# A change to a kernel

A Trainium2 kernel in Tile for eight cores. Each change is traced through the code before it is run; then its result is given, and at the end why.

## The inputs

From the reference program:

~~~python
D_MODEL = 2048
BATCH = 1
SEQ = 256
DEPTH = 2
RMS_EPS = 1e-6
GLA_WIDTH = D_MODEL // 2
GLA_HEADS = 4
GLA_KEY_WIDTH = GLA_WIDTH // 2
GLA_DK = GLA_KEY_WIDTH // GLA_HEADS
GLA_DV = GLA_WIDTH // GLA_HEADS
GLA_GATE_RANK = 16
GLA_GATE_TAU = 16.0
GLA_CHUNK = 64
GLA_SPLITS = (GLA_KEY_WIDTH, GLA_KEY_WIDTH, GLA_WIDTH, GLA_WIDTH, GLA_GATE_RANK)
GLA_COLS = sum(GLA_SPLITS)
RWKV_WIDTH = D_MODEL - GLA_WIDTH
RWKV_HEAD = 64
RWKV_HEADS = RWKV_WIDTH // RWKV_HEAD
RWKV_DECAY_LORA = max(32, int(round(1.8 * RWKV_WIDTH ** 0.5 / 32)) * 32)
RWKV_AAA_LORA = max(32, int(round(1.8 * RWKV_WIDTH ** 0.5 / 32)) * 32)
RWKV_GATE_LORA = max(32, int(round(0.6 * RWKV_WIDTH ** 0.8 / 32)) * 32)
RWKV_SPLITS = (RWKV_WIDTH, RWKV_WIDTH, RWKV_WIDTH, RWKV_DECAY_LORA, RWKV_AAA_LORA, RWKV_GATE_LORA)
RWKV_COLS = sum(RWKV_SPLITS)
RWKV_LN_EPS = RWKV_HEAD * 1e-5
MIX_IN_COLS = GLA_COLS + RWKV_COLS
MOBA_HEADS = 16
MOBA_HD = D_MODEL // MOBA_HEADS
MOBA_BLOCK = 256
~~~

The reference program's inputs, by name, type and shape, before any split over the cores:

~~~text
x: bfloat16 [1, 256, 2048]
norm_mix: bfloat16 [2, 2048]
norm_ffn: bfloat16 [2, 2048]
norm_final: bfloat16 [2048]
mix_in_w: bfloat16 [1, 2048, 6448]
gla_gate_w2: bfloat16 [1, 16, 512]
gla_gate_b: bfloat16 [1, 512]
gla_norm: bfloat16 [1, 256]
rwkv_mu: bfloat16 [1, 3360]
rwkv_w0: bfloat16 [1, 1024]
rwkv_w2: bfloat16 [1, 64, 1024]
rwkv_a0: bfloat16 [1, 1024]
rwkv_a2: bfloat16 [1, 64, 1024]
rwkv_g2: bfloat16 [1, 160, 1024]
rwkv_k_k: bfloat16 [1, 1024]
rwkv_k_a: bfloat16 [1, 1024]
rwkv_r_k: bfloat16 [1, 16, 64]
rwkv_ln_w: bfloat16 [1, 1024]
rwkv_ln_b: bfloat16 [1, 1024]
mix_out_w: bfloat16 [1, 2048, 2048]
attn_qkv_w: bfloat16 [1, 2048, 6144]
attn_out_w: bfloat16 [1, 2048, 2048]
ffn_gate_w: bfloat16 [2, 2048, 5632]
ffn_up_w: bfloat16 [2, 2048, 5632]
ffn_down_w: bfloat16 [2, 5632, 2048]
~~~

## The kernel

This version passes the check below. Parts that the changes do not touch are left out, as marked.

~~~python
import math
import numpy as np
from concourse import mybir
import concourse.bass as bass
AX = ("core_a", "core_b", "hbm")
BF = mybir.dt.bfloat16
F32 = mybir.dt.float32
U16 = mybir.dt.uint16
I32 = mybir.dt.int32
ACT = mybir.ActivationFunctionType
OP = mybir.AluOpType
XY = mybir.AxisListType
PE = mybir.EngineType.PE
G8 = [list(range(8))]
KAPPA = -0.6065306597126334
def input_shard_spec():
    col = (None, None, AX)
    return {
        "mix_in_w": col, "mix_out_w": col, "attn_out_w": col,
        "ffn_gate_w": col, "ffn_up_w": col, "ffn_down_w": (None, AX, None),
        "norm_ffn": (None, AX), "norm_final": (AX,),
        "rwkv_w0": (None, AX), "rwkv_a0": (None, AX), "rwkv_k_k": (None, AX), "rwkv_k_a": (None, AX),
        "rwkv_ln_w": (None, AX), "rwkv_ln_b": (None, AX), "rwkv_r_k": (None, AX, None),
        "rwkv_w2": col, "rwkv_a2": col, "rwkv_g2": col,
        "gla_gate_w2": (None, None, ("core_a", "core_b")), "gla_gate_b": (None, ("core_a", "core_b")),
        "gla_norm": (None, "hbm"),
    }
def const_tables():
    i = np.arange(128)
    eye = np.eye(128)
    st = (i[:, None] < i[None, :]).astype(np.float32)
    inc = (i[:, None] <= i[None, :]).astype(np.float32)
    lo = (i[:, None] > i[None, :]).astype(np.float32)
    def blk(b):
        return (i[:, None] // b == i[None, :] // b).astype(np.float32)
    lev = []
    for b in (8, 16, 32, 64):
        lev.append(blk(2 * b) * (1 - blk(b)) * st)
    cols = [eye, st, inc, st, inc, lo, blk(8)] + lev + [blk(64)]
    hm = np.stack([(i < 64), (i >= 64)], 1).astype(np.float32)
    ones = np.ones((128, 1), np.float32)
    cb = np.concatenate(cols + [hm, ones, ones], 1)
    t = i[:, None]
    s = np.arange(256)[None, :]
    D = (s - (t + 128)).astype(np.float32)
    M = np.where(D <= 0, 0.0, -1e30).astype(np.float32)
    cf = np.concatenate([np.minimum(D, 0.0), M, np.ones((128, 128), np.float32)], 1).astype(np.float32)
    sl = np.zeros((8, 2), np.float32)
    for c in range(8):
        for j in range(2):
            sl[c, j] = 2.0 ** (-8.0 * (2 * c + j + 1) / 16)
    return cb, cf, sl
C_I, C_M4, C_LO, C_B8, C_LEV, C_B64, C_HM, C_ONE = 0, 128, 640, 768, 896, 1408, 1536, 1538
def kernel(tc, ins, outs):
# ... lines 55 to 57 left out
    cb_d = nc.inline_tensor(cb_np.astype(ml_dtypes.bfloat16), name="ctab_bf")
    cf_d = nc.inline_tensor(cf_np, name="ctab_f32")
    sl_d = nc.inline_tensor(sl_np, name="ctab_slope")
    pid = nc.partition_id()
    V, S, T, GP = nc.vector, nc.scalar, nc.tensor, nc.gpsimd
    dma = nc.sync.dma_start
    NCB = cb_np.shape[1]
    with tc.sbuf_pool(name="wp", bufs=1) as wp, tc.sbuf_pool(name="sb", bufs=1) as sb, \
            tc.psum_pool(name="ps", bufs=8) as psp:
        def pt(name):
            return psp.tile([128, 512], F32, name=name, tag="b")
        def ptb(name):
            return psp.tile([128, 8, 128], BF, name=name, tag="b")
        def mm(out, lhsT, rhs, start=True, stop=True):
            T.matmul(out, lhsT, rhs, start=start, stop=stop)
        def rsqrt_mean(y, ss, n, eps, nm):
            t = sb.tile([128, 2], F32, name="nt_" + nm)
            V.tensor_scalar(t[:, 0:1], ss, 0.5 / n, 0.5 * eps, OP.mult, OP.add)
            V.tensor_scalar(y.bitcast(I32), t[:, 0:1].bitcast(I32), -0.5, 1597463007.0 - 2.0 ** 22, OP.mult, OP.add)
            for _ in range(2):
                V.scalar_tensor_tensor(t[:, 1:2], y, t[:, 0:1], y, OP.mult, OP.mult)
                V.scalar_tensor_tensor(y, t[:, 1:2], 1.5, y, OP.subtract, OP.mult)
        x_sb = sb.tile([128, 2, 2048], BF, name="x_sb", tag="t1")
        pr = sb.tile([35, 128], BF, name="pr")
        V.memset(pr[:], 0.0)
        dma(out=pr[0:16, :], in_=ins["norm_mix"][0, :].rearrange("(k p) -> k p", p=128))
        cb = sb.tile([128, NCB], BF, name="cb")
        dma(out=x_sb[:, 0, :], in_=ins["x"][0, 0:128, :])
        nc.scalar.dma_start(out=cb[:], in_=cb_d[:, :])
        wm = wp.tile([128, 16, 806], BF, name="wm", tag="w_a")
        for c in range(8):
            dma(out=wm[:, 2 * c:2 * c + 2, :], in_=ins["mix_in_w"][0, c * 256:(c + 1) * 256, :].rearrange("(k p) c -> p k c", p=128))
            if c == 1:
                dma(out=x_sb[:, 1, :], in_=ins["x"][0, 128:256, :])
        ident = cb[:, C_I:C_I + 128]
        q2 = nc.scalar.dma_start
        q2(out=pr[16:18, :], in_=ins["norm_mix"][1, bass.ds(pid * 256, 256)].rearrange("(k p) -> k p", p=128))
        q2(out=pr[18:22, :], in_=ins["norm_ffn"][:, :].rearrange("l (k p) -> (l k) p", p=128))
        q2(out=pr[22:25, :], in_=ins["rwkv_mu"][0, 0:3072].rearrange("(j c) -> j c", j=3)[:, bass.ds(pid * 128, 128)])
        q2(out=pr[25:27, :], in_=ins["rwkv_mu"][0, 3072:3328].rearrange("(k p) -> k p", p=128))
        q2(out=pr[27:28, :], in_=ins["rwkv_mu"][0:1, 3232:3360])
        for r_, nm in ((28, "rwkv_w0"), (29, "rwkv_a0"), (30, "rwkv_k_k"), (31, "rwkv_k_a"), (33, "gla_gate_b")):
            q2(out=pr[r_:r_ + 1, :], in_=ins[nm][0:1, :])
        q2(out=pr[32:33, :], in_=ins["rwkv_r_k"][0, :, :].rearrange("h n -> (h n)").unsqueeze(0))
        cf = sb.tile([128, 640], F32, name="cf")
        q2(out=cf[:], in_=cf_d[:, :])
        slo = sb.tile([128, 2], F32, name="slo")
        q2(out=slo[:], in_=sl_d[bass.ds(pid, 1), :].to_broadcast([128, 2]))
        fb = sb.tile([128, 640], BF, name="fb")
        q2(out=fb[:, 0:128], in_=ins["rwkv_ln_w"][0:1, :].to_broadcast([128, 128]))
        q2(out=fb[:, 128:256], in_=ins["rwkv_ln_b"][0:1, :].to_broadcast([128, 128]))
        q2(out=fb[:, 256:384], in_=ins["gla_norm"][0:1, :].to_broadcast([128, 128]))
        q2(out=fb[:, 384:640], in_=ins["norm_final"][:].unsqueeze(0).to_broadcast([128, 256]))
        lw2 = sb.tile([128, 5, 128], BF, name="lw2")
        GP.memset(lw2[:], 0.0)
        q2(out=lw2[0:64, 0, :], in_=ins["rwkv_w2"][0])
        q2(out=lw2[64:128, 1, :], in_=ins["rwkv_a2"][0])
        q2(out=lw2[:, 2, :], in_=ins["rwkv_g2"][0, 0:128, :])
        q2(out=lw2[96:128, 3, :], in_=ins["rwkv_g2"][0, 128:160, :])
        q2(out=lw2[0:16, 4, :], in_=ins["gla_gate_w2"][0])
        wmo = wp.tile([128, 16, 256], BF, name="wmo", tag="w_o")
        for c in range(2):
            dma(out=wmo[:, 8 * c:8 * c + 8, :], in_=ins["mix_out_w"][0, c * 1024:(c + 1) * 1024, :].rearrange("(k p) c -> p k c", p=128))
        wg, wu, wd = [None, None], [None, None], [None, None]
        def load_ffn(l):
            wg[l] = wp.tile([128, 16, 704], BF, name=f"wg{l}", tag="w_g")
            wu[l] = wp.tile([128, 16, 704], BF, name=f"wu{l}", tag="w_u")
            for c in range(8):
                dma(out=wg[l][:, 2 * c:2 * c + 2, :], in_=ins["ffn_gate_w"][l, c * 256:(c + 1) * 256, :].rearrange("(k p) c -> p k c", p=128))
                dma(out=wu[l][:, 2 * c:2 * c + 2, :], in_=ins["ffn_up_w"][l, c * 256:(c + 1) * 256, :].rearrange("(k p) c -> p k c", p=128))
            wd[l] = wp.tile([128, 6, 2048], BF, name=f"wd{l}", tag="w_a")
            for k in range(5):
                dma(out=wd[l][:, k, :], in_=ins["ffn_down_w"][l, k * 128:(k + 1) * 128, :])
            dma(out=wd[l][0:64, 5, :], in_=ins["ffn_down_w"][l, 640:704, :])
        load_ffn(0)
        psw = ptb("psw")
        T.transpose(psw[:, 0, 0:35], pr[:, :], ident[0:35, 0:35])
        pb = sb.tile([128, 35], BF, name="pb")
        V.tensor_copy(pb[:], psw[:, 0, 0:35])
        pf = sb.tile([128, 41], F32, name="pf")
# ... lines 138 to 143 left out
        rkb = sb.tile([128, 2], BF, name="rkb")
        V.tensor_scalar(rkb[:], cb[:, C_HM:C_HM + 2], pf[:, 32:33], None, OP.mult)
        bias = sb.tile([128, 2, 256], F32, name="bias")
        for j in range(2):
            V.scalar_tensor_tensor(bias[:, j, :], cf[:, 0:256], slo[:, j:j + 1], cf[:, 256:512], OP.mult, OP.add)
        ones_f = cf[:, 512:640]
        m4 = cb[:, C_M4:C_M4 + 512].bitcast(U16)
        mlo = cb[:, C_LO:C_LO + 128].bitcast(U16)
        minc = cb[:, C_M4 + 128:C_M4 + 256].bitcast(U16)
        one_b = cb[:, C_ONE:C_ONE + 1]
        hres = [sb.tile([128, 2, 128], F32, name=f"hres{h}") for h in range(2)]
        Pgb = wp.tile([128, 2, 8, 806], BF, name="Pgb", tag="w_p")
        Pg = [Pgb[:, h, :, :] for h in range(2)]
        xgb = sb.tile([128, 2, 16, 128], BF, name="xgb", tag="t2")
        sq = sb.tile([128, 2048], BF, name="sqx", tag="t3")
        def proj(h):
            xg = xgb[:, h, :, :]
            for c in range(2):
                p = ptb(f"xt{h}{c}")
                for k in range(8):
                    T.transpose(p[:, k, :], x_sb[:, h, (8 * c + k) * 128:(8 * c + k + 1) * 128], ident)
                V.tensor_tensor(xg[:, 8 * c:8 * c + 8, :], p[:], pb[:, 8 * c:8 * c + 8].unsqueeze(2).to_broadcast([128, 8, 128]), OP.mult)
            ss = sb.tile([128, 2], F32, name=f"ssx{h}")
            S.activation(sq[:], x_sb[:, h, :], ACT.Square, accum_out=ss[:, 0:1])
            rsqrt_mean(ss[:, 1:2], ss[:, 0:1], 2048, 1e-6, f"x{h}")
            p = ptb(f"xr{h}")
            for c in range(2):
                T.transpose(p[:, c, :], x_sb[:, h, bass.ds(pid * 256 + c * 128, 128)], ident)
            S.copy(hres[h][:], p[:, 0:2, :])
            pp = [pt(f"pp{h}{j}") for j in range(2)]
            for k in range(16):
                for j in range(2):
                    mm(pp[j][:, 0:403], xg[:, k, :], wm[:, k, j * 403:(j + 1) * 403], k == 0, k == 15)
            po = sb.tile([128, 806], BF, name=f"po{h}", tag=f"act{h}")
            S.activation(po[:, 0:403], pp[0][:, 0:403], ACT.Copy, scale=ss[:, 1:2])
            V.tensor_scalar(po[:, 403:806], pp[1][:, 0:403], ss[:, 1:2], None, OP.mult)
            with tc.collective(replica_groups=G8, shared_outs=[Pg[h]], sems=1, stream=f"s{h}") as cc:
                i = cc.remote_dma_broadcast_einops(Pg[h], po[:], remote_sem=cc.sems[0], repeat="R p f -> S p R f")
                cc.wait_inc(cc.sems[0], i, acquire=[Pg[h]])
        proj(0)
        proj(1)
        stA = {}
        trw = [sb.tile([128, 6, 132], BF, name=f"trw{h}") for h in range(2)]
        V.memset(trw[0][:, :, 0:1], 0.0)
        attm = sb.tile([128, 128], BF, name="attm")
        sc4 = [sb.tile([128, 4, 128], BF, name=f"sc4{j}") for j in range(2)]
        nlo = sb.tile([128, 2, 128], BF, name="nlo")
        GP.memset(attm[:], 0.0)
        GP.memset(nlo[:], 0.0)
        for j in range(2):
            GP.memset(sc4[j][:], 0.0)
        CS = sb.tile([128, 129], F32, name="CS")
        V.memset(CS[:, 0:1], 0.0)
        def mixer(h, oT):
            P = Pg[h].rearrange("p r f -> p (r f)")
            def w(shape, dt, nm):
                return sb.tile(shape, dt, name=f"{nm}")
            pg = ptb(f"pgla{h}")
            hd = pid // 2
            T.transpose(pg[:, 0, :], P[:, bass.ds(hd * 128, 128)], ident)
            T.transpose(pg[:, 1, :], P[:, bass.ds(hd * 128 + 512, 128)], ident)
            T.transpose(pg[0:16, 2, :], P[:, 3072:3088], ident)
            pr_ = ptb(f"prw{h}")
            for j in range(3):
                T.transpose(pr_[:, j, :], P[:, bass.ds(pid * 128 + 3088 + 1024 * j, 128)], ident)
            T.transpose(pr_[:, 3, :], P[:, 6160:6288], ident)
            T.transpose(pr_[:, 4, :], P[:, 6288:6416], ident)
            T.transpose(pr_[:, 5, :], P[:, 6320:6448], ident)
            tr = trw[h]
            V.tensor_copy(tr[:, 3:6, 1:129], pr_[:, 3:6, :])
# ... lines 214 to 241 left out
            V.tensor_tensor(gq[:], gq[:], fb[:, 256:384], OP.mult)
            V.tensor_tensor_scan(CS[:, 1:129], ones_f, sa[:, 0, :], 0.0, OP.mult, OP.add)
            km = w([128, 2], F32, "km")
            V.tensor_scalar(km[:, 0:1], CS[:, 64:65], -KAPPA, None, OP.mult)
            V.tensor_scalar(km[:, 1:2], CS[:, 64:65], KAPPA, None, OP.mult)
            E1 = w([128, 129], F32, "E1")
            E2 = w([128, 128], F32, "E2")
            S.activation(E1[:], CS[:], ACT.Exp, scale=KAPPA, bias=km[:, 0:1])
            S.activation(E2[:], CS[:, 1:129], ACT.Exp, scale=-KAPPA, bias=km[:, 1:2])
            kkr = w([128, 128], F32, "kkr")
            V.tensor_scalar(kkr[:], lr[:, 1, :], pf[:, 30:31], None, OP.mult)
            sqk = w([128, 128], BF, "sqk")
            S.activation(sqk[:], kkr[:], ACT.Square)
            pk = pt(f"pk{h}")
            mm(pk[:, 0:128], cb[:, C_B64:C_B64 + 128], sqk[:])
# ... lines 257 to 276 left out
            for j in range(2):
# ... lines 278 to 282 left out
                mm(pj[:, 0:128], rk[q, 0, :], bt[q, :])
                V.copy_predicated(sc4[j][:].rearrange("p a t -> p (a t)"), m4, psc[:])
                V.copy_predicated(nlo[:, j, :], mlo, pj[:, 0:128])
            b8 = cb[:, C_B8:C_B8 + 128]
            nd = w([128, 2, 2, 128], BF, "nd")
# ... lines 288 to 294 left out
            p1 = w([128, 2, 2, 128], BF, "p1")
            V.tensor_tensor(p1[:], nd[:], ident.unsqueeze(1).unsqueeze(1).to_broadcast([128, 2, 2, 128]), OP.add)
            pa = pt(f"pa{h}")
            pav = pa[:].rearrange("p (j a t) -> p j a t", j=2, a=2)
# ... lines 299 to 322 left out
            for l in range(4):
# ... lines 324 to 326 left out
                X = w([128, 2, 128], BF, "X")
# ... lines 328 to 335 left out
                if l < 3:
                    V.tensor_tensor(dn[:], pyv[:], d[:], OP.add)
                else:
                    V.tensor_tensor(dn[:, :, 1, :], pyv[:, :, 1, :], d[:, :, 1, :], OP.add)
                d = dn
            pv = ptb(f"pv{h}")
            T.transpose(pv[:, 0, :], lr[:, 2, :], ident)
            if h == 0:
                T.transpose(pv[:, 1, :], kt[:], ident)
                T.transpose(pv[:, 2, :], bt[:], ident)
            nv = 3 if h == 0 else 1
            vt = w([128, 3, 128], BF, f"vt{h}")
            S.copy(vt[:, 0:nv, :], pv[:, 0:nv, :])
            s0 = None
            if h == 1:
                s0 = w([128, 128], BF, "s0")
                em = w([128, 1], F32, "em")
                S.activation(em[:], CS[:, 64:65], ACT.Exp, scale=KAPPA)
                V.tensor_scalar(s0[:], stA["rw"][:], em[:], None, OP.mult)
            prh = pt(f"prh{h}")
            with tc.manual_schedule(engines={PE}):
                if h == 1:
                    mm(prh[:, 0:128], rk[:, 0, :], s0[:], True, False)
                for j in range(2):
                    v_ = slice(64 * j, 64 * j + 64)
                    mm(prh[:, v_], sc4[j][:, 0, :], vt[:, 0, v_], h == 0, h == 0 or j == 1)
            rhs = w([128, 128], BF, "rhs")
            S.copy(rhs[:], prh[:, 0:128])
# ... lines 364 to 367 left out
            U = w([128, 128], BF, "U")
            S.copy(U[:], pu[:, 0:128])
            pY = pt(f"pY{h}")
            with tc.manual_schedule(engines={PE}):
                if h == 1:
                    mm(pY[:, 0:128], rk[:, 1, :], s0[:], True, False)
                for j in range(2):
                    v_ = slice(64 * j, 64 * j + 64)
                    mm(pY[:, v_], sc4[j][:, 1, :], vt[:, 0, v_], h == 0, False)
                    mm(pY[:, v_], sc4[j][:, 3, :], U[:, v_], False, h == 0 or j == 1)
            if h == 0:
                pS = pt("pS")
                mm(pS[:, 0:128], vt[:, 1, :], vt[:, 0, :], True, False)
                mm(pS[:, 0:128], vt[:, 2, :], U[:], False, True)
                srw = w([128, 128], F32, "srw")
                V.scalar_tensor_tensor(srw[:], pS[:, 0:128], E1[:, 128:129], cb[:, C_B64:C_B64 + 128], OP.mult, OP.mult)
                stA["rw"] = srw
            pG = pt(f"pG{h}")
            mm(pG[:, 0:128], sgb[:, 0, :], lw2[:, 2, :], True, False)
# ... lines 387 to 390 left out
            BB = w([128, 128], F32, "BB")
            LG = w([128, 128], F32, "LG")
# ... lines 393 to 424 left out
            gc = w([128, 128], F32, "gc")
            V.tensor_tensor_scan(gc[:], ones_f, la[:], 0.0, OP.mult, OP.add)
            gm = w([128, 2], F32, "gm")
            V.tensor_scalar(gm[:, 0:1], gc[:, 63:64], -1.0 / 16, None, OP.mult)
# ... lines 429 to 437 left out
            mm(pat[:, 0:128], ktl[:], qt[:])
            V.copy_predicated(attm[:], minc, pat[:, 0:128])
            Vg = P[:, bass.ds(hd * 256 + 1024, 256)]
            po_ = pt(f"pog{h}")
            with tc.manual_schedule(engines={PE}):
                mm(po_[:, 0:256], attm[:], Vg, True, h == 0)
                if h == 1:
                    gs0 = w([128, 256], BF, "gs0")
# ... lines 446 to 449 left out
            if h == 0:
                pkt = ptb("pkt")
                T.transpose(pkt[:, 0, :], ktl[:], ident)
                ktm = w([128, 128], BF, "ktm")
                S.copy(ktm[:], pkt[:, 0, :])
                pSg = pt("pSg")
                mm(pSg[:, 0:256], ktm[:], Vg)
                sgl = w([128, 256], F32, "sgl")
                V.tensor_scalar(sgl[:], pSg[:, 0:256], gE[:, 0, 127:128], None, OP.mult)
                stA["gl"] = sgl
            osq = w([128, 256], BF, "osq")
            sso = w([128, 2], F32, "sso")
            osb = w([128, 256], F32, "osb")
            S.copy(osb[:], po_[:, 0:256])
            S.activation(osq[:], osb[:], ACT.Square, accum_out=sso[:, 0:1])
            S.activation(sso[:, 1:2], sso[:, 0:1], ACT.Ln, scale=1.0 / 256, bias=pf[:, 39:40])
            S.activation(sso[:, 1:2], sso[:, 1:2], ACT.Exp, scale=-0.5)
            V.scalar_tensor_tensor(oc[:, 0, :], osb[:, bass.ds((pid % 2) * 128, 128)], sso[:, 1:2], gq[:], OP.mult, OP.mult)
            pot = ptb(f"pot{h}")
            for c in range(2):
                T.transpose(pot[:, c, :], oc[:, c, :], ident)
            S.copy(oT[:], pot[:, 0:2, :])
        def gather(h, dst, src):
            with tc.collective(replica_groups=G8, shared_outs=[dst], sems=1, stream=f"s{h}") as cc:
                i = cc.remote_dma_broadcast_einops(dst, src, remote_sem=cc.sems[0], repeat="R p f -> S p R f")
                cc.wait_inc(cc.sems[0], i, acquire=[dst])
        def a2a(h, dst, src):
            with tc.collective(replica_groups=G8, shared_outs=[dst], sems=1, stream=f"s{h}") as cc:
                i = cc.remote_dma_broadcast_einops(dst, src, remote_sem=cc.sems[0], rearrange="R p S f -> S p R f")
                cc.wait_inc(cc.sems[0], i, acquire=[dst])
        oTt = [sb.tile([128, 2, 128], BF, name=f"oT{h}") for h in range(2)]
        oAllb = sb.tile([128, 2, 8, 256], BF, name="oAllb", tag="t2")
        oAll = [oAllb[:, h, :, :] for h in range(2)]
        pay = [sb.tile([128, 258], BF, name=f"pay{h}") for h in range(2)]
        hAll = [sb.tile([128, 8, 258], BF, name=f"hAll{h}") for h in range(2)]
        ztb = sb.tile([128, 2, 8, 256], BF, name="ztb", tag="t3")
        zrb = sb.tile([128, 2, 8, 256], BF, name="zrb", tag="t1")
        zt = [ztb[:, h, :, :] for h in range(2)]
        zr = [zrb[:, h, :, :] for h in range(2)]
        def hi_lo(h, ss):
            V.tensor_copy(pay[h][:, 256:257], ss)
            V.tensor_tensor(pay[h][:, 257:258], ss, pay[h][:, 256:257], OP.subtract)
        def send_h(h, gcol):
            sqh = sb.tile([128, 2, 128], BF, name=f"sqh{h}", tag=f"sqh{h}")
            for c in range(2):
                V.tensor_scalar(pay[h][:, c * 128:(c + 1) * 128], hres[h][:, c, :], pf[:, gcol + c:gcol + c + 1], None, OP.mult)
            S.activation(sqh[:], hres[h][:], ACT.Square)
            pss = pt(f"pss{h}")
            with tc.manual_schedule(engines={PE}):
                for c in range(2):
                    mm(pss[:, 0:1], sqh[:, c, :], one_b, c == 0, c == 1)
            hi_lo(h, pss[:, 0:1])
            gather(h, hAll[h][:], pay[h][:])
        def out_proj(h, wo, mixer_order):
            gather(h, oAll[h], oTt[h][:].rearrange("p c t -> p (c t)"))
            for c in range(2):
                p = pt(f"pop{h}{c}")
                n = 0
                with tc.manual_schedule(engines={PE}):
                    for R in range(8):
                        for cc_ in range(2):
                            kt_ = cc_ * 8 + R if mixer_order else 2 * R + cc_
                            mm(p[:, 0:128], wo[:, kt_, c * 128:(c + 1) * 128], oAll[h][:, R, cc_ * 128:(cc_ + 1) * 128], n == 0, n == 15)
                            n += 1
                V.tensor_tensor(hres[h][:, c, :], p[:, 0:128], hres[h][:, c, :], OP.add)
        def rstd(h):
            r = sb.tile([128, 2], F32, name=f"r{h}")
            V.reduce_sum(r[:, 0:1], hAll[h][:, :, 256:258], axis=XY.XY)
            rsqrt_mean(r[:, 1:2], r[:, 0:1], 2048, 1e-6, f"r{h}")
            return r
        def ffn(h, l):
            r = rstd(h)
            act = sb.tile([128, 704], BF, name=f"act{h}", tag=f"act{h}")
            sgt = sb.tile([128, 704], BF, name="sgt")
            for j in range(2):
                pgt = pt(f"pgt{h}")
                pup = pt(f"pup{h}")
                js = slice(j * 352, (j + 1) * 352)
                with tc.manual_schedule(engines={PE}):
                    for k in range(16):
                        xT = hAll[h][:, k // 2, (k % 2) * 128:(k % 2) * 128 + 128]
                        mm(pgt[:, 0:352], xT, wg[l][:, k, js], k == 0, k == 15)
                        mm(pup[:, 0:352], xT, wu[l][:, k, js], k == 0, k == 15)
                S.activation(sgt[:, js], pgt[:, 0:352], ACT.Silu, scale=r[:, 1:2])
                V.scalar_tensor_tensor(act[:, js], pup[:, 0:352], r[:, 1:2], sgt[:, js], OP.mult, OP.mult)
            pat_ = ptb(f"pact{h}")
            aT = sb.tile([128, 6, 128], BF, name=f"aT{h}")
            for k in range(6):
                n = 128 if k < 5 else 64
                T.transpose(pat_[0:n, k, :], act[:, k * 128:k * 128 + n], ident)
            S.copy(aT[:, 0:5, :], pat_[:, 0:5, :])
            V.tensor_copy(aT[0:64, 5, :], pat_[0:64, 5, :])
            zv = zt[h].rearrange("p s f -> p (s f)")
            for q in range(4):
                p = pt(f"pdn{h}{q}")
                with tc.manual_schedule(engines={PE}):
                    if l == 0:
                        for c in range(4):
                            for k in range(6):
                                n = 128 if k < 5 else 64
                                mm(p[:, c * 128:(c + 1) * 128], wd[l][0:n, k, (4 * q + c) * 128:(4 * q + c + 1) * 128], aT[0:n, k, :], k == 0, k == 5)
                    else:
                        for k in range(6):
                            n = 128 if k < 5 else 64
                            mm(p[:], aT[0:n, k, :], wd[l][0:n, k, q * 512:(q + 1) * 512], k == 0, k == 5)
                if q % 2 == 0:
                    S.copy(zv[:, q * 512:(q + 1) * 512], p[:])
                else:
                    V.tensor_copy(zv[:, q * 512:(q + 1) * 512], p[:])
            a2a(h, zr[h], zt[h])
            ph = pt(f"ph{h}")
            with tc.manual_schedule(engines={PE}):
                for R in range(8):
                    mm(ph[:, 0:256], ident, zr[h][:, R, :], R == 0, R == 7)
            return ph
        kT = sb.tile([128, 2, 256], BF, name="kT")
        vT = [sb.tile([128, 256], BF, name=f"vT{h}") for h in range(2)]
        def attn(h):
            r = rstd(h)
            pqk, pvv = pt(f"pqk{h}"), pt(f"pvv{h}")
            with tc.manual_schedule(engines={PE}):
                for k in range(16):
                    xT = hAll[h][:, k // 2, (k % 2) * 128:(k % 2) * 128 + 128]
                    mm(pqk[:], xT, wqkv[:, k, 0:2, :].rearrange("p a c -> p (a c)"), k == 0, k == 15)
                    mm(pvv[:, 0:256], xT, wqkv[:, k, 2, :], k == 0, k == 15)
            qk = sb.tile([128, 512], BF, name="qk")
            V.tensor_scalar(qk[:], pqk[:], r[:, 1:2], None, OP.mult)
            S.activation(vT[h][:], pvv[:, 0:256], ACT.Copy, scale=r[:, 1:2])
            pq = ptb(f"pqT{h}")
            for j in range(4):
                T.transpose(pq[:, j, :], qk[:, j * 128:(j + 1) * 128], ident)
            qT = sb.tile([128, 2, 128], BF, name="qT")
            S.copy(qT[:], pq[:, 0:2, :])
            V.tensor_copy(kT[:, :, h * 128:(h + 1) * 128], pq[:, 2:4, :])
            nk = 128 * (h + 1)
            pl = pt(f"pl{h}")
            plv = pl[:].rearrange("p (j s) -> p j s", j=2)
            for j in range(2):
                mm(plv[:, j, 0:nk], qT[:, j, :], kT[:, j, 0:nk])
            lg = sb.tile([128, 2, 256], F32, name="lg")
            V.scalar_tensor_tensor(lg[:, :, 0:nk], plv[:, :, 0:nk], 128 ** -0.5, bias[:, :, 256 - nk:256], OP.mult, OP.add)
            mx = sb.tile([128, 2], F32, name="mx")
            V.reduce_max(mx[:], lg[:, :, 0:nk], axis=XY.X)
            V.tensor_scalar(mx[:], mx[:], -1.0, None, OP.mult)
            pe_ = sb.tile([128, 2, 256], BF, name="pe_")
            sm = sb.tile([128, 2], F32, name="sm")
            for j in range(2):
                S.activation(pe_[:, j, 0:nk], lg[:, j, 0:nk], ACT.Exp, bias=mx[:, j:j + 1], accum_out=sm[:, j:j + 1])
            V.reciprocal(sm[:], sm[:])
            for j in range(2):
                V.tensor_scalar(pe_[:, j, 0:nk], pe_[:, j, 0:nk], sm[:, j:j + 1], None, OP.mult)
            ppt = ptb(f"ppt{h}")
            for j in range(2):
                for b in range(h + 1):
                    T.transpose(ppt[:, j * 2 + b, :], pe_[:, j, b * 128:(b + 1) * 128], ident)
            pT = sb.tile([128, 4, 128], BF, name="pT")
            if h == 1:
                V.tensor_copy(pT[:], ppt[:, 0:4, :])
            else:
                for j in range(2):
                    V.tensor_copy(pT[:, 2 * j, :], ppt[:, 2 * j, :])
            po = pt(f"poa{h}")
            with tc.manual_schedule(engines={PE}):
                for j in range(2):
                    for b in range(h + 1):
                        mm(po[:, j * 128:(j + 1) * 128], vT[b][:, j * 128:(j + 1) * 128], pT[:, j * 2 + b, :], b == 0, b == h)
            S.copy(oTt[h][:], po[:, 0:256].rearrange("p (c t) -> p c t", c=2))
        def add_res(h, ph):
            V.tensor_tensor(hres[h][:], ph[:, 0:256].rearrange("p (c t) -> p c t", c=2), hres[h][:], OP.add)
        def final(h, htok, ph):
            hf = sb.tile([128, 256], F32, name=f"hf{h}")
            V.tensor_tensor(hf[:], ph[:, 0:256], htok[:].rearrange("p c t -> p (c t)"), OP.add)
            sqf = sb.tile([128, 256], BF, name=f"sqf{h}", tag=f"sqh{h}")
            ssf = sb.tile([128, 1], F32, name=f"ssf{h}")
            S.activation(sqf[:], hf[:], ACT.Square, accum_out=ssf[:])
            V.tensor_tensor(pay[h][:, 0:256], hf[:], fb[:, 384:640], OP.mult)
            hi_lo(h, ssf[:])
            gather(h, hAll[h][:], pay[h][:])
            r = rstd(h)
            o = osb_
            S.activation(o[:, h, 0:1024].rearrange("p (r f) -> p r f", r=4), hAll[h][:, 0:4, 0:256], ACT.Copy, scale=r[:, 1:2])
            V.tensor_scalar(o[:, h, 1024:2048].rearrange("p (r f) -> p r f", r=4), hAll[h][:, 4:8, 0:256], r[:, 1:2], None, OP.mult)
            dma(out=outs[0][0, h * 128:(h + 1) * 128, 0:1024], in_=o[:, h, 0:1024])
            nc.scalar.dma_start(out=outs[0][0, h * 128:(h + 1) * 128, 1024:2048], in_=o[:, h, 1024:2048])
        def res_tok(h):
            p = pt(f"prt{h}")
            hb = sb.tile([128, 2, 128], F32, name=f"htok{h}")
            for c in range(2):
                T.transpose(p[:, c * 128:(c + 1) * 128], hres[h][:, c, :], idf)
            V.tensor_copy(hb[:], p[:, 0:256].rearrange("p (c t) -> p c t", c=2))
            return hb
        idf_t = sb.tile([128, 128], F32, name="idf")
        V.tensor_copy(idf_t[:], ident)
        idf = idf_t[:]
        for h in range(2):
            mixer(h, oTt[h])
            out_proj(h, wmo, True)
            send_h(h, 18)
        wqkv = wp.tile([128, 16, 3, 256], BF, name="wqkv", tag="w_p")
# ... lines 649 to 652 left out
        wao = wp.tile([128, 16, 256], BF, name="wao", tag="w_o")
        for c in range(2):
            dma(out=wao[:, 8 * c:8 * c + 8, :], in_=ins["attn_out_w"][0, c * 1024:(c + 1) * 1024, :].rearrange("(k p) c -> p k c", p=128))
        for h in range(2):
            ph = ffn(h, 0)
            add_res(h, ph)
            send_h(h, 16)
        load_ffn(1)
# ... lines 661 to 664 left out
        osb_ = sb.tile([128, 2, 2048], BF, name="o_sb", tag="t2")
        for h in range(2):
            ht = res_tok(h)
            ph = ffn(h, 1)
            final(h, ht, ph)
~~~

## The check

Each version is built for the chip and then run in the instruction-level simulator with its race detector on. The run must end, and the outputs must be finite and agree with the reference within bounds. A version can fail by a data race, a semaphore race, a deadlock, NaN or inf, wrong values, a read of memory that it has not written, or a refusal by the build. The simulator fills memory that was never written with NaN and refuses most reads of bytes that still belong to an earlier tile. Tile gives a tile its slot at its first write; tiles of one tag take their slots in the order in which the code first writes them, while other ready work may be reordered; a deadlock over slots is found when the kernel is built.

## Change 1, to the kernel above

~~~diff
--- before.py
+++ after.py
@@ -63,11 +63,24 @@
     dma = nc.sync.dma_start
     NCB = cb_np.shape[1]
     with tc.sbuf_pool(name="wp", bufs=1) as wp, tc.sbuf_pool(name="sb", bufs=1) as sb, \
-            tc.psum_pool(name="ps", bufs=8) as psp:
+            tc.sbuf_pool(name="mx0", bufs=1) as mx0, tc.sbuf_pool(name="mx1", bufs=1) as mx1, \
+            tc.psum_pool(name="ps", bufs=4) as psp:
+        half = [0]
+        bump = {}
+        def ov(h, region, shape, dt, name):
+            n = int(np.prod(shape[1:])) * (4 if dt == F32 else 2)
+            o = bump.get((h, region), 0)
+            bump[(h, region)] = o + (n + 31) // 32 * 32
+            return (mx0, mx1)[h].tile(shape, dt, name=name, offset=o)
+        later_tiles = {}
+        def lt(h, shape, dt, name):
+            if (h, name) not in later_tiles:
+                later_tiles[(h, name)] = ov(h, "l", shape, dt, f"{name}_l{h}")
+            return later_tiles[(h, name)]
         def pt(name):
-            return psp.tile([128, 512], F32, name=name, tag="b")
+            return psp.tile([128, 512], F32, name=name, tag=f"b{half[0]}")
         def ptb(name):
-            return psp.tile([128, 8, 128], BF, name=name, tag="b")
+            return psp.tile([128, 8, 128], BF, name=name, tag=f"b{half[0]}")
         def mm(out, lhsT, rhs, start=True, stop=True):
             T.matmul(out, lhsT, rhs, start=start, stop=stop)
         def rsqrt_mean(y, ss, n, eps, nm):
@@ -99,8 +112,10 @@
         for r_, nm in ((28, "rwkv_w0"), (29, "rwkv_a0"), (30, "rwkv_k_k"), (31, "rwkv_k_a"), (33, "gla_gate_b")):
             q2(out=pr[r_:r_ + 1, :], in_=ins[nm][0:1, :])
         q2(out=pr[32:33, :], in_=ins["rwkv_r_k"][0, :, :].rearrange("h n -> (h n)").unsqueeze(0))
-        cf = sb.tile([128, 640], F32, name="cf")
-        q2(out=cf[:], in_=cf_d[:, :])
+        cf = mx1.tile([128, 512], F32, name="cf", offset=0)
+        q2(out=cf[:], in_=cf_d[:, 0:512])
+        ones_t = sb.tile([128, 128], F32, name="ones_t")
+        V.memset(ones_t[:], 1.0)
         slo = sb.tile([128, 2], F32, name="slo")
         q2(out=slo[:], in_=sl_d[bass.ds(pid, 1), :].to_broadcast([128, 2]))
         fb = sb.tile([128, 640], BF, name="fb")
@@ -146,7 +161,7 @@
         bias = sb.tile([128, 2, 256], F32, name="bias")
         for j in range(2):
             V.scalar_tensor_tensor(bias[:, j, :], cf[:, 0:256], slo[:, j:j + 1], cf[:, 256:512], OP.mult, OP.add)
-        ones_f = cf[:, 512:640]
+        ones_f = ones_t[:]
         m4 = cb[:, C_M4:C_M4 + 512].bitcast(U16)
         mlo = cb[:, C_LO:C_LO + 128].bitcast(U16)
         minc = cb[:, C_M4 + 128:C_M4 + 256].bitcast(U16)
@@ -155,8 +170,8 @@
         Pgb = wp.tile([128, 2, 8, 806], BF, name="Pgb", tag="w_p")
         Pg = [Pgb[:, h, :, :] for h in range(2)]
         xgb = sb.tile([128, 2, 16, 128], BF, name="xgb", tag="t2")
-        sq = sb.tile([128, 2048], BF, name="sqx", tag="t3")
         def proj(h):
+            half[0] = h
             xg = xgb[:, h, :, :]
             for c in range(2):
                 p = ptb(f"xt{h}{c}")
@@ -164,6 +179,7 @@
                     T.transpose(p[:, k, :], x_sb[:, h, (8 * c + k) * 128:(8 * c + k + 1) * 128], ident)
                 V.tensor_tensor(xg[:, 8 * c:8 * c + 8, :], p[:], pb[:, 8 * c:8 * c + 8].unsqueeze(2).to_broadcast([128, 8, 128]), OP.mult)
             ss = sb.tile([128, 2], F32, name=f"ssx{h}")
+            sq = (mx0, mx1)[h].tile([128, 2048], BF, name=f"sqx{h}", offset=2048)
             S.activation(sq[:], x_sb[:, h, :], ACT.Square, accum_out=ss[:, 0:1])
             rsqrt_mean(ss[:, 1:2], ss[:, 0:1], 2048, 1e-6, f"x{h}")
             p = ptb(f"xr{h}")
@@ -174,7 +190,7 @@
             for k in range(16):
                 for j in range(2):
                     mm(pp[j][:, 0:403], xg[:, k, :], wm[:, k, j * 403:(j + 1) * 403], k == 0, k == 15)
-            po = sb.tile([128, 806], BF, name=f"po{h}", tag=f"act{h}")
+            po = (mx0, mx1)[h].tile([128, 806], BF, name=f"po{h}", offset=6144)
             S.activation(po[:, 0:403], pp[0][:, 0:403], ACT.Copy, scale=ss[:, 1:2])
             V.tensor_scalar(po[:, 403:806], pp[1][:, 0:403], ss[:, 1:2], None, OP.mult)
             with tc.collective(replica_groups=G8, shared_outs=[Pg[h]], sems=1, stream=f"s{h}") as cc:
@@ -185,19 +201,22 @@
         stA = {}
         trw = [sb.tile([128, 6, 132], BF, name=f"trw{h}") for h in range(2)]
         V.memset(trw[0][:, :, 0:1], 0.0)
-        attm = sb.tile([128, 128], BF, name="attm")
-        sc4 = [sb.tile([128, 4, 128], BF, name=f"sc4{j}") for j in range(2)]
-        nlo = sb.tile([128, 2, 128], BF, name="nlo")
-        GP.memset(attm[:], 0.0)
-        GP.memset(nlo[:], 0.0)
-        for j in range(2):
-            GP.memset(sc4[j][:], 0.0)
-        CS = sb.tile([128, 129], F32, name="CS")
-        V.memset(CS[:, 0:1], 0.0)
+        attm_ = [sb.tile([128, 128], BF, name=f"attm{h}") for h in range(2)]
+        sc4_ = [[sb.tile([128, 4, 128], BF, name=f"sc4{h}{j}") for j in range(2)] for h in range(2)]
+        nlo_ = [sb.tile([128, 2, 128], BF, name=f"nlo{h}") for h in range(2)]
+        CS_ = [sb.tile([128, 129], F32, name=f"CS{h}") for h in range(2)]
+        for h in range(2):
+            GP.memset(attm_[h][:], 0.0)
+            GP.memset(nlo_[h][:], 0.0)
+            for j in range(2):
+                GP.memset(sc4_[h][j][:], 0.0)
+            V.memset(CS_[h][:, 0:1], 0.0)
         def mixer(h, oT):
+            half[0] = h
             P = Pg[h].rearrange("p r f -> p (r f)")
+            attm, sc4, nlo, CS = attm_[h], sc4_[h], nlo_[h], CS_[h]
             def w(shape, dt, nm):
-                return sb.tile(shape, dt, name=f"{nm}")
+                return ov(h, "m", shape, dt, f"{nm}_{h}")
             pg = ptb(f"pgla{h}")
             hd = pid // 2
             T.transpose(pg[:, 0, :], P[:, bass.ds(hd * 128, 128)], ident)
@@ -379,7 +398,7 @@
                 pS = pt("pS")
                 mm(pS[:, 0:128], vt[:, 1, :], vt[:, 0, :], True, False)
                 mm(pS[:, 0:128], vt[:, 2, :], U[:], False, True)
-                srw = w([128, 128], F32, "srw")
+                srw = sb.tile([128, 128], F32, name="srw")
                 V.scalar_tensor_tensor(srw[:], pS[:, 0:128], E1[:, 128:129], cb[:, C_B64:C_B64 + 128], OP.mult, OP.mult)
                 stA["rw"] = srw
             pG = pt(f"pG{h}")
@@ -454,7 +473,7 @@
                 S.copy(ktm[:], pkt[:, 0, :])
                 pSg = pt("pSg")
                 mm(pSg[:, 0:256], ktm[:], Vg)
-                sgl = w([128, 256], F32, "sgl")
+                sgl = sb.tile([128, 256], F32, name="sgl")
                 V.tensor_scalar(sgl[:], pSg[:, 0:256], gE[:, 0, 127:128], None, OP.mult)
                 stA["gl"] = sgl
             osq = w([128, 256], BF, "osq")
@@ -481,26 +500,28 @@
         oAllb = sb.tile([128, 2, 8, 256], BF, name="oAllb", tag="t2")
         oAll = [oAllb[:, h, :, :] for h in range(2)]
         pay = [sb.tile([128, 258], BF, name=f"pay{h}") for h in range(2)]
-        hAll = [sb.tile([128, 8, 258], BF, name=f"hAll{h}") for h in range(2)]
-        ztb = sb.tile([128, 2, 8, 256], BF, name="ztb", tag="t3")
+        hAll = [lt(h, [128, 8, 258], BF, "hAll") for h in range(2)]
         zrb = sb.tile([128, 2, 8, 256], BF, name="zrb", tag="t1")
-        zt = [ztb[:, h, :, :] for h in range(2)]
+        zt_ = [lt(h, [128, 8, 256], BF, "zt") for h in range(2)]
+        zt = [zt_[h][:] for h in range(2)]
         zr = [zrb[:, h, :, :] for h in range(2)]
         def hi_lo(h, ss):
             V.tensor_copy(pay[h][:, 256:257], ss)
             V.tensor_tensor(pay[h][:, 257:258], ss, pay[h][:, 256:257], OP.subtract)
         def send_h(h, gcol):
-            sqh = sb.tile([128, 2, 128], BF, name=f"sqh{h}", tag=f"sqh{h}")
+            half[0] = h
+            sqh = lt(h, [128, 256], BF, "sqh")
             for c in range(2):
                 V.tensor_scalar(pay[h][:, c * 128:(c + 1) * 128], hres[h][:, c, :], pf[:, gcol + c:gcol + c + 1], None, OP.mult)
-            S.activation(sqh[:], hres[h][:], ACT.Square)
+            S.activation(sqh[:], hres[h][:].rearrange("p c t -> p (c t)"), ACT.Square)
             pss = pt(f"pss{h}")
             with tc.manual_schedule(engines={PE}):
                 for c in range(2):
-                    mm(pss[:, 0:1], sqh[:, c, :], one_b, c == 0, c == 1)
+                    mm(pss[:, 0:1], sqh[:, c * 128:(c + 1) * 128], one_b, c == 0, c == 1)
             hi_lo(h, pss[:, 0:1])
             gather(h, hAll[h][:], pay[h][:])
         def out_proj(h, wo, mixer_order):
+            half[0] = h
             gather(h, oAll[h], oTt[h][:].rearrange("p c t -> p (c t)"))
             for c in range(2):
                 p = pt(f"pop{h}{c}")
@@ -513,14 +534,16 @@
                             n += 1
                 V.tensor_tensor(hres[h][:, c, :], p[:, 0:128], hres[h][:, c, :], OP.add)
         def rstd(h):
+            half[0] = h
             r = sb.tile([128, 2], F32, name=f"r{h}")
             V.reduce_sum(r[:, 0:1], hAll[h][:, :, 256:258], axis=XY.XY)
             rsqrt_mean(r[:, 1:2], r[:, 0:1], 2048, 1e-6, f"r{h}")
             return r
         def ffn(h, l):
+            half[0] = h
             r = rstd(h)
-            act = sb.tile([128, 704], BF, name=f"act{h}", tag=f"act{h}")
-            sgt = sb.tile([128, 704], BF, name="sgt")
+            act = lt(h, [128, 704], BF, "act")
+            sgt = lt(h, [128, 704], BF, "sgt")
             for j in range(2):
                 pgt = pt(f"pgt{h}")
                 pup = pt(f"pup{h}")
@@ -533,7 +556,7 @@
                 S.activation(sgt[:, js], pgt[:, 0:352], ACT.Silu, scale=r[:, 1:2])
                 V.scalar_tensor_tensor(act[:, js], pup[:, 0:352], r[:, 1:2], sgt[:, js], OP.mult, OP.mult)
             pat_ = ptb(f"pact{h}")
-            aT = sb.tile([128, 6, 128], BF, name=f"aT{h}")
+            aT = lt(h, [128, 6, 128], BF, "aT")
             for k in range(6):
                 n = 128 if k < 5 else 64
                 T.transpose(pat_[0:n, k, :], act[:, k * 128:k * 128 + n], ident)
@@ -543,15 +566,9 @@
             for q in range(4):
                 p = pt(f"pdn{h}{q}")
                 with tc.manual_schedule(engines={PE}):
-                    if l == 0:
-                        for c in range(4):
-                            for k in range(6):
-                                n = 128 if k < 5 else 64
-                                mm(p[:, c * 128:(c + 1) * 128], wd[l][0:n, k, (4 * q + c) * 128:(4 * q + c + 1) * 128], aT[0:n, k, :], k == 0, k == 5)
-                    else:
-                        for k in range(6):
-                            n = 128 if k < 5 else 64
-                            mm(p[:], aT[0:n, k, :], wd[l][0:n, k, q * 512:(q + 1) * 512], k == 0, k == 5)
+                    for k in range(6):
+                        n = 128 if k < 5 else 64
+                        mm(p[:], aT[0:n, k, :], wd[l][0:n, k, q * 512:(q + 1) * 512], k == 0, k == 5)
                 if q % 2 == 0:
                     S.copy(zv[:, q * 512:(q + 1) * 512], p[:])
                 else:
@@ -559,12 +576,18 @@
             a2a(h, zr[h], zt[h])
             ph = pt(f"ph{h}")
             with tc.manual_schedule(engines={PE}):
-                for R in range(8):
-                    mm(ph[:, 0:256], ident, zr[h][:, R, :], R == 0, R == 7)
+                if l == 0:
+                    for c in range(2):
+                        for R in range(8):
+                            mm(ph[:, c * 128:(c + 1) * 128], zr[h][:, R, c * 128:(c + 1) * 128], ident, R == 0, R == 7)
+                else:
+                    for R in range(8):
+                        mm(ph[:, 0:256], ident, zr[h][:, R, :], R == 0, R == 7)
             return ph
         kT = sb.tile([128, 2, 256], BF, name="kT")
         vT = [sb.tile([128, 256], BF, name=f"vT{h}") for h in range(2)]
         def attn(h):
+            half[0] = h
             r = rstd(h)
             pqk, pvv = pt(f"pqk{h}"), pt(f"pvv{h}")
             with tc.manual_schedule(engines={PE}):
@@ -572,13 +595,13 @@
                     xT = hAll[h][:, k // 2, (k % 2) * 128:(k % 2) * 128 + 128]
                     mm(pqk[:], xT, wqkv[:, k, 0:2, :].rearrange("p a c -> p (a c)"), k == 0, k == 15)
                     mm(pvv[:, 0:256], xT, wqkv[:, k, 2, :], k == 0, k == 15)
-            qk = sb.tile([128, 512], BF, name="qk")
+            qk = lt(h, [128, 512], BF, "qk")
             V.tensor_scalar(qk[:], pqk[:], r[:, 1:2], None, OP.mult)
             S.activation(vT[h][:], pvv[:, 0:256], ACT.Copy, scale=r[:, 1:2])
             pq = ptb(f"pqT{h}")
             for j in range(4):
                 T.transpose(pq[:, j, :], qk[:, j * 128:(j + 1) * 128], ident)
-            qT = sb.tile([128, 2, 128], BF, name="qT")
+            qT = lt(h, [128, 2, 128], BF, "qT")
             S.copy(qT[:], pq[:, 0:2, :])
             V.tensor_copy(kT[:, :, h * 128:(h + 1) * 128], pq[:, 2:4, :])
             nk = 128 * (h + 1)
@@ -586,13 +609,13 @@
             plv = pl[:].rearrange("p (j s) -> p j s", j=2)
             for j in range(2):
                 mm(plv[:, j, 0:nk], qT[:, j, :], kT[:, j, 0:nk])
-            lg = sb.tile([128, 2, 256], F32, name="lg")
+            lg = lt(h, [128, 2, 256], F32, "lg")
             V.scalar_tensor_tensor(lg[:, :, 0:nk], plv[:, :, 0:nk], 128 ** -0.5, bias[:, :, 256 - nk:256], OP.mult, OP.add)
-            mx = sb.tile([128, 2], F32, name="mx")
+            mx = lt(h, [128, 2], F32, "mx")
             V.reduce_max(mx[:], lg[:, :, 0:nk], axis=XY.X)
             V.tensor_scalar(mx[:], mx[:], -1.0, None, OP.mult)
-            pe_ = sb.tile([128, 2, 256], BF, name="pe_")
-            sm = sb.tile([128, 2], F32, name="sm")
+            pe_ = lt(h, [128, 2, 256], BF, "pe_")
+            sm = lt(h, [128, 2], F32, "sm")
             for j in range(2):
                 S.activation(pe_[:, j, 0:nk], lg[:, j, 0:nk], ACT.Exp, bias=mx[:, j:j + 1], accum_out=sm[:, j:j + 1])
             V.reciprocal(sm[:], sm[:])
@@ -602,7 +625,7 @@
             for j in range(2):
                 for b in range(h + 1):
                     T.transpose(ppt[:, j * 2 + b, :], pe_[:, j, b * 128:(b + 1) * 128], ident)
-            pT = sb.tile([128, 4, 128], BF, name="pT")
+            pT = lt(h, [128, 4, 128], BF, "pT")
             if h == 1:
                 V.tensor_copy(pT[:], ppt[:, 0:4, :])
             else:
@@ -617,9 +640,10 @@
         def add_res(h, ph):
             V.tensor_tensor(hres[h][:], ph[:, 0:256].rearrange("p (c t) -> p c t", c=2), hres[h][:], OP.add)
         def final(h, htok, ph):
-            hf = sb.tile([128, 256], F32, name=f"hf{h}")
+            half[0] = h
+            hf = lt(h, [128, 256], F32, "hf")
             V.tensor_tensor(hf[:], ph[:, 0:256], htok[:].rearrange("p c t -> p (c t)"), OP.add)
-            sqf = sb.tile([128, 256], BF, name=f"sqf{h}", tag=f"sqh{h}")
+            sqf = lt(h, [128, 256], BF, "sqh")
             ssf = sb.tile([128, 1], F32, name=f"ssf{h}")
             S.activation(sqf[:], hf[:], ACT.Square, accum_out=ssf[:])
             V.tensor_tensor(pay[h][:, 0:256], hf[:], fb[:, 384:640], OP.mult)
@@ -632,13 +656,14 @@
             dma(out=outs[0][0, h * 128:(h + 1) * 128, 0:1024], in_=o[:, h, 0:1024])
             nc.scalar.dma_start(out=outs[0][0, h * 128:(h + 1) * 128, 1024:2048], in_=o[:, h, 1024:2048])
         def res_tok(h):
+            half[0] = h
             p = pt(f"prt{h}")
-            hb = sb.tile([128, 2, 128], F32, name=f"htok{h}")
+            hb = lt(h, [128, 2, 128], F32, "htok")
             for c in range(2):
                 T.transpose(p[:, c * 128:(c + 1) * 128], hres[h][:, c, :], idf)
             V.tensor_copy(hb[:], p[:, 0:256].rearrange("p (c t) -> p c t", c=2))
             return hb
-        idf_t = sb.tile([128, 128], F32, name="idf")
+        idf_t = lt(0, [128, 128], F32, "idf")
         V.tensor_copy(idf_t[:], ident)
         idf = idf_t[:]
         for h in range(2):
~~~

### Trace

1. Hunks, in diff order.
 - Pools: `mx0` and `mx1` are added, with tiles placed at explicit byte offsets. PSUM goes from one tag of 8 buffers to tags `b0` and `b1` of 4 each, chosen by `half[0]`. `ov` keeps one bump counter per (half, region), and `lt` caches a tile per (half, name).
 - `cf` moves to `mx1` offset 0 with 512 columns, and `ones_t` replaces its last 128 columns.
 - `sq` goes to offset 2048 and `po` to offset 6144 of the half's pool.
 - `attm`, `sc4`, `nlo` and `CS` get one copy per half.
 - `w` in the mixer becomes `ov(h, "m", ...)`. `srw` and `sgl` go to `sb`.
 - `hAll`, `zt`, `sqh`, `act`, `sgt`, `aT`, the attention temporaries, `hf`, `htok` and `idf` become `lt` tiles in region "l".
 - The down projection of layer 0 becomes token-major, and the transposition moves to the sum over `R`.

2. PSUM. 2 tags × 4 buffers = 8 banks, equal to before. `psw` is made while `half[0]` is 0, so it is a `b0` tile. `proj(0)` writes `xt00`, `xt01`, `xr0`, `pp00`, `pp01`: the fifth needs the slot of `xt00`, whose only reader is the `V.tensor_tensor` into `xg`. That reader waits on no later bank. In `ffn`, `pgt` and `pup` for `j=0` and `j=1` are four tiles; `pact` reuses the first after Silu has read it. `attn` has `pqk`, `pvv`, `pq`, `pl`, then `ppt` after `pqk` is evacuated. The mixer's middle has left-out lines, so its live count cannot be formed.

3. Is the new layer-0 arithmetic right? `mm(p[:], aT[0:n, k, :], wd[l][0:n, k, q*512:...])` gives [tokens, 512 features], one bank. `zt` then holds 256 feature columns per destination `S`. In the sum, `mm(ph[:, c*128:...], zr[h][:, R, c*128:...], ident, R == 0, R == 7)` computes `zr.T @ I`, features on partitions, tokens on columns, as `add_res` expects for `hres[h][:, c, :]`. Two groups share the bank: `c=1` starts after `c=0` has taken all eight terms. The Trainium skill's PSUM page says that a first matmul clears written-bits over the bank, not data, so the finished `c=0` sums stay. The arithmetic closes.

4. `cf` and `ones_f`. The DMA fills 512 columns = 2048 bytes, exactly [0, 2048) of `mx1`; `bias` reads columns 0:256 and 256:512. `sqx1` covers [2048, 6144) and `po1` [6144, 7756), disjoint from it and from each other. `ones_t` is memset to 1.0 before `ones_f` reads it in the scans. These names have a writer before each read.

5. Per-half masks: the loop memsets `attm_[h]`, `nlo_[h]`, both `sc4_[h][j]`, and column 0 of `CS_[h]`; the mixer rebinds by `h`. `sqh` becomes [128, 256], and the source is rearranged to match; slices `c*128` select the same data. `sqf` in `final` uses the same cached tile with the same shape.

6. State across halves: `stA["rw"]` and `stA["gl"]` are read by mixer 1. They live in `sb`, so no region reuse affects them.

7. Offsets in region "l" of half 0, by the order of `lt` calls. `hAll` has 8 × 258 × 2 = 4128 bytes, [0, 4128). `zt` has 8 × 256 × 2 = 4096 bytes, [4128, 8224). The `ffn`, `attn`, `send_h` and `res_tok` bodies have not been called yet when `idf_t = lt(0, [128, 128], F32, "idf")` is reached. So `idf` takes 512 bytes, [8224, 8736) of `mx0`.

8. Offsets in region "m" of half 0 also start at 0, in the same pool. How far does mixer 0 reach? Printed `w` calls alone, rounded to 32: `km` 32, `E1` 544, `E2` 512, `kkr` 512, `sqk` 256, `nd` 1024, `p1` 1024, `X` 512 on each of four trips of `for l in range(4)` = 2048, `vt` 768, `rhs` 256, `U` 256, `BB` 512, `LG` 512, `gc` 512, `gm` 32, `ktm` 256, `osq` 512, `sso` 32, `osb` 1024. The running sum is 10624 bytes. Left-out lines can only add to it, since the counter never goes back. The bump is contiguous apart from rounding, so some mixer-0 tile that the code writes covers [8224, 8736).

9. Is the overlap between "m" and "l" harmless because of lifetimes? For `hAll` and `zt`: their first writes are the gather in `send_h(0)` and the copies in `ffn(0, 0)`. `send_h` follows `out_proj`, which depends on `oTt[0]`, the mixer's end. The mixer's tiles can be released first, so those pairs are sequential.

10. The same question for `idf`. Its write, `V.tensor_copy(idf_t[:], ident)`, stands before the loop `mixer(h, oTt[h])`. Its read is in `res_tok`: `T.transpose(p[:, c * 128:(c + 1) * 128], hres[h][:, c, :], idf)`, called for both halves just before `ffn(h, 1)`. So `idf` is live over both mixers, layer 0, the attention, and up to the last layer.

11. What must the mixer tile on [8224, 8736) wait for? It is first written after `idf` in code order, and takes its bytes when the earlier holder is released. A tile is released after all its accessors, and the last accessor of `idf` is the transpose of `hres[1]` in `res_tok(1)`. That transpose reads `hres`, which `out_proj` updates from `oAll`, filled from `oTt`, the mixer's output. Mixer 0 itself needs the blocked tile to make `oTt[0]`. The cycle is: mixer tile → release of `idf` → `res_tok` → `hres` → `out_proj(0)` → mixer tile.

12. Can reordering break it? Delaying the copy into `idf` until after mixer 0 would make it legal, but the copy needs only `cb`, and it precedes the overlapping mixer tiles in the code's order of first writes. If the mixer bytes were taken anyway, the later reads would find another tile's data; nothing printed rewrites `idf`.

13. Remaining places. In half 1, region "l" has no `idf`; `hAll` and `zt` begin after mixer 1, and later tiles such as `act` follow in the code. `htok` is written after layer 0 at a fresh offset within "l". No second long-lived tile stands before a mixer in either pool.

14. Weighing: steps 7 to 11 give a cycle that follows from printed sizes alone. The alternative, a stale read of `idf`, needs the builder to hand out bytes before their holder's release. The forecast is a deadlock over the bytes of `idf`, met when the schedule is built.

Verdict before the run: it deadlocks (chance of passing: 5 in 100).

### Result

The version deadlocked.

~~~text
concourse.bass_interp.DeadlockException: Deadlock detected!
Tile fk_0_459 (needed by I-460, InstTensorScalarPtr from kernel.py::282) is waiting for a slot of tag 'offset=7744 bytes=512 bufs=1 align_bytes=32' of pool 'mx0' (bufs=1); live tiles on the bytes of that tag's free slots: idf_l0_398.
Tile rk_0_462 (needed by I-464, InstTensorTensor from kernel.py::286) is waiting for a slot of tag 'offset=8256 bytes=512 bufs=1 align_bytes=32' of pool 'mx0' (bufs=1); live tiles on the bytes of that tag's free slots: idf_l0_398.
Tile wqkv_1075 (needed by I-1076, InstDMACopy from kernel.py::676) is waiting for a slot of tag 'w_p' of pool 'wp' (bufs=1); all of that tag's slots are held by Pgb_208.
Tile wao_1082 (needed by I-1083, InstDMACopy from kernel.py::680) is waiting for a slot of tag 'w_o' of pool 'wp' (bufs=1); all of that tag's slots are held by wmo_162.
Tile wg1_1451 (needed by I-1453, InstDMACopy from kernel.py::141) is waiting for a slot of tag 'w_g' of pool 'wp' (bufs=1); all of that tag's slots are held by wg0_165.
Tile wu1_1452 (needed by I-1454, InstDMACopy from kernel.py::142) is waiting for a slot of tag 'w_u' of pool 'wp' (bufs=1); all of that tag's slots are held by wu0_166.
Tile wd1_1469 (needed by I-1470, InstDMACopy from kernel.py::145) is waiting for a slot of tag 'w_a' of pool 'wp' (bufs=1); all of that tag's slots are held by wd0_183.
If the tiles on a line above must be live at the same time, raise bufs= for their tag or give some of them another tag.
If tiles on the same bytes must be live at the same time, give one of them other bytes, for example with offset= or a larger ring window.
Core 0, ins I-461, InstTensorTensor from kernel.py::283 deadlocked waiting for instruction I-460, InstTensorScalarPtr from kernel.py::282 to complete in instruction I-461
Core 0, ins I-466, InstTensorTensor from kernel.py::288 deadlocked waiting for instruction I-461, InstTensorTensor from kernel.py::283 to complete in instruction I-466
[cut]
~~~

## Trying a fix

Steps 10 and 11 found this cycle. `idf_l0_398` holds [8224, 8736) of `mx0`; `fk_0_459`, at [7744, 8256), and `rk_0_462`, at [8256, 8768), both cross it. The `wp` lines follow from the stall. `idf` needs bytes outside the mixer's region, in `sb` as before.

~~~diff
--- before.py
+++ after.py
@@ -664,5 +664,5 @@
             V.tensor_copy(hb[:], p[:, 0:256].rearrange("p (c t) -> p c t", c=2))
             return hb
-        idf_t = lt(0, [128, 128], F32, "idf")
+        idf_t = sb.tile([128, 128], F32, name="idf")
         V.tensor_copy(idf_t[:], ident)
         idf = idf_t[:]
~~~

`idf` no longer lies under any mixer tile, and every other `lt` tile is first written after its half's mixer. The tiles of half 0 after `zt` move down by 512 bytes without overlapping each other, and `sb` grows by 512 bytes. The risks are the unseen space total and a shortage of the four PSUM banks per half later in the mixer, which the early stall could hide. Neither outweighs the repair. Chance of passing: 80 in 100.

The patched version was refused by the build.

~~~text
ValueError: Not enough space for pool "mx1" with 31.84375 kb per partition, max_allocated=0 in MemoryType.SB. There was 31.5 kb per partition left
Pool allocated at kernel.py:66
~~~

### A second try, on top of the first

The first cause stands unrefuted, but its patch fell short on space: the build refused before any schedule. `mx1` wants 31.84375 kb, 32608 bytes, and 31.5 kb, 32256 bytes, are left, so 352 are missing; the patch put 512 into `sb`. The printed `lt` tiles of half 1 sum to 20832 bytes and `po1` ends at 7756, so the mixer's region sets the size of `mx1`, and likely that of `mx0`. The `lt` region of half 0 then has unused room beneath its pool's size. A repair must free 352 bytes outside it. `kT`, 1024 bytes of `sb`, is written only in `attn`, after both mixers, so it can be an `lt` tile of half 0, unlike `idf`. Its own bytes in that region let it live across both halves.

~~~diff
--- before.py
+++ after.py
@@ -585,5 +585,5 @@
                         mm(ph[:, 0:256], ident, zr[h][:, R, :], R == 0, R == 7)
             return ph
-        kT = sb.tile([128, 2, 256], BF, name="kT")
+        kT = lt(0, [128, 2, 256], BF, "kT")
         vT = [sb.tile([128, 256], BF, name=f"vT{h}") for h in range(2)]
         def attn(h):
~~~

`sb` gives back 1024 bytes, so 32.5 kb should be left against 31.84375 kb. The `lt` region of half 0 ends at 21856 bytes, likely well under mixer 0's extent, so `mx0` should not grow. `kT` waits only for tiles of mixer 0, which its inputs already follow. The remaining risk is a fault hidden so far, above all the four PSUM banks per half around the left-out mixer lines. Chance of passing: 80 in 100.

The patched version passed the check.

The pass confirms that `idf` and `kT` can live in their new places and that the space total now closes; it does not measure how large `mx0` is, which the second cause inferred past left-out lines and marked likely. The patched version was not run on a chip. The patch cures the fault and keeps the per-half layout; it gives up 512 bytes of `sb` for `idf`. `vT`, also 1024 bytes of `sb`, could have moved instead of `kT`.

## Why change 1 failed

The deciding rule is that a tile takes its bytes at its first write, in code order where tiles overlap, and keeps them until its last access. Before the change `idf` had bytes of its own in `sb`, and so had the mixer's temporaries, so its long life blocked nothing.

The second refusal has a rule of its own: all SBUF pools that are open at the same time must fit together in a partition, and a pool of placed tiles is as large as its furthest region. A tile that lives across both halves costs nothing extra if it goes, at offsets of its own, into the shorter region of such a pool, provided that this region does not become the longer one and that no tile of the other region must wait for work that depends on that same tile, nor that same tile for an instruction that writes it or depends on it. A first write that follows every access to the tiles of the longer region is enough for the second part. `kT` meets that condition, and `idf`, copied before the mixers, does not.

On a chip. The build stops while the instructions are being ordered, so no program exists and nothing reaches a chip.

The trace in hindsight. The forecast was right. Step 11 decided it, on the byte ranges of steps 7 and 8; the recount gives the same 8224 to 8736 and the same lower bound of 10624 bytes. One wording is false: step 8 says that some mixer-0 tile covers [8224, 8736), and step 11 speaks of one tile on that range. No single tile covers it: `fk_0` ends at 8256 and `rk_0` begins there, so each meets a part. The conclusion does not change.

Step 11's circle is also loose in one link: it starts from the transpose of `hres[1]` but ends at `out_proj(0)`, which updates `hres[0]`. The circle that closes directly runs through `res_tok(0)`, whose transposes also hold `idf` and read `hres[0]`. One through `hres[1]` runs through `out_proj(1)` and mixer 1, which reads mixer 0's state from `stA`.

The bound of step 8 did not need the left-out lines, though those lines hold the tiles that collide. That mixer 0 needs them for its output was inferred in step 11, and the message's chain from I-460 through I-461 to I-466 agrees.

Step 2 left the mixer's PSUM count open. The patched version keeps the tags `b0` and `b1` with 4 buffers and passes, so the doubt is settled for the check.

No step totals the SBUF pools. The first try therefore met a budget with little room: its message leaves 32256 bytes, so without the 512 bytes of `idf` in `sb`, and with `mx0` no larger, 32768 would have been left for a pool of 32608.

To carry over. When two groups of tiles share byte offsets in one pool on the ground that one group comes later, list each tile's first write and last read in code order. If one is written before the earlier group's tiles on its bytes, and any of its reads depends on those tiles, it holds the bytes that they need, and the build deadlocks. Before moving such a tile to another pool, total the space as well.
